# A change to a kernel

A Trainium2 kernel in raw Bass. Each change is traced through the code before it is run; then its result is given, and at the end why.

## The inputs

From the reference program:

~~~python
D_MODEL = 1024
BATCH = 1
SEQ = 256
DEPTH = 1
GRID_W = 64
CTX_LEN = 256
RMS_EPS = 1e-6
D_MIX = 2 * D_MODEL
HEAD_DIM = 64
SSD_WIDTH = D_MIX // 2
SSD_HEADS = SSD_WIDTH // HEAD_DIM
SSD_GROUPS = 4
SSD_HPG = SSD_HEADS // SSD_GROUPS
SSD_STATE = 128
SSD_CONV = 5
SSD_CHUNK = 128
SSD_CONV_DIM = SSD_WIDTH + 2 * SSD_GROUPS * SSD_STATE
HY_WIDTH = D_MIX - SSD_WIDTH
HY_HEADS = HY_WIDTH // HEAD_DIM
HY_ORDER = 2
HY_SHORT = 3
HY_EMB = 33
HY_BANDS = (HY_EMB - 1) // 2
HY_HIDDEN = 64
HY_TARGET = 1e-2
HY_FAST_DECAY = 0.3
HY_SLOW_DECAY = 1.5
HY_MAX_DECAY = math.log(HY_TARGET) / HY_FAST_DECAY
HY_MIN_DECAY = math.log(HY_TARGET) / HY_SLOW_DECAY
PEER_HEADS = 8
PEER_KEYS = 128
PEER_EXPERTS = PEER_KEYS * PEER_KEYS
PEER_TOPK = 16
PEER_DKEY = 256
PEER_BLOCK = 128
OFF_XBC = SSD_WIDTH
OFF_DT = OFF_XBC + SSD_CONV_DIM
OFF_HY = OFF_DT + 2 * SSD_HEADS
D_IN_PROJ = OFF_HY + (HY_ORDER + 1) * HY_WIDTH
DEPTH_2 = 2
CHUNK = 64
D_MIX_2 = D_MODEL
A_HEADS = 6
A_HEAD_DIM = 64
def setup_inputs(seed=0):
    out = dict(first_inputs(seed))
    for name, value in second_inputs(seed + 1).items():
        if name != "x":
            out[name + "_2"] = value
    return out
def setup_inputs(seed=0):
    import zlib
    import numpy as np
    out = dict(_drawn_inputs(seed))
    spreads = {}
    factors = {'ssd_d': 3.331,
     'ssd_norm': 3.019,
     'a_w_up_2': 7.981,
     'a_ln_b_2': 3.832,
     'a_v_down_2': 4.089,
     'a_v_up_2': 4.314,
     'c_ln_g_2': 3.414,
     'c_ln_b_2': 12.549}
    for name, (base, spread) in spreads.items():
        noise = np.random.default_rng([zlib.crc32(name.encode()), seed]).standard_normal(out[name].shape)
        drawn = base * np.exp(spread * noise) if base else spread * noise
        out[name] = jnp.asarray(drawn.astype(out[name].dtype))
    for name, factor in factors.items():
        out[name] = (out[name] * factor).astype(out[name].dtype)
    return out
~~~

## The kernel

This version passes the check below. Parts that the changes do not touch are left out, as marked.

~~~python
import math
from contextlib import ExitStack
import numpy as np
import concourse.bass as bass
from concourse import mybir
ACT = mybir.ActivationFunctionType
ALU = mybir.AluOpType
F32 = mybir.dt.float32
F32R = mybir.dt.float32r
I32 = mybir.dt.int32
U32 = mybir.dt.uint32
AX_X = mybir.AxisListType.X
P = 128
D = 1024
KD = D // P
T = 256
TT = T // P
EPS = 1e-6
BANK = 512
HEADS, HD, GROUPS, HPG, NSTATE = 16, 64, 4, 4, 128
# ... lines 21 to 32 left out
AH, AW = 6, 384
# ... lines 34 to 37 left out
BQK, BNOPE, BROPE, BV, BHEADS = 96, 64, 32, 64, 6
BQL, BKVL = 256, 128
B_COLS = BQL + BKVL + BROPE
CG, CGD, CW = 4, 64, 256
C_COLS = 2 * CW
CH = 64
NCH = T // CH
FD, FE, NE = 2816, 3584, 8
# ... lines 46 to 52 left out
    at, out = 0, {}
# ... lines 54 to 60 left out
        self.cols, self.ident, self.ones, self.zero = cols, ident, ones, zero
    def col(self, name, first=0, number=None):
        at, n = COL[name]
        return self.cols[:, at + first:at + (first + number if number else n)]
class Chain:
    def __init__(self, engine, semaphore, base=0):
        self.engine, self.semaphore, self.base, self.n = engine, semaphore, base, 0
    def tick(self, ins):
        self.n += 1
        return ins.then_inc(self.semaphore, 1)
    def settle(self):
        self.engine.wait_ge(self.semaphore, self.base + self.n)
    def link(self, ins):
        self.tick(ins)
        self.settle()
class Stage:
    def __init__(self, nc, name):
        self.nc, self.name, self.stack, self.sems = nc, name, ExitStack(), []
    def __enter__(self):
        self.stack.__enter__()
        return self
    def __exit__(self, *error):
        self.stack.__exit__(*error)
        if not error[0]:
            self.nc.clear_and_free_semaphores(self.sems)
            self.nc.all_engine_barrier()
    def sb(self, name, shape, dtype=F32):
        return self.stack.enter_context(self.nc.sbuf_tensor(f"{self.name}_{name}", shape, dtype))
    def ps(self, name, shape, dtype=F32):
        return self.stack.enter_context(self.nc.psum_tensor(f"{self.name}_{name}", shape, dtype))
    def sem(self, name):
        s = self.nc.alloc_semaphore(f"{self.name}_{name}")
        self.sems.append(s)
        return s
def stage_constants(nc, k, cols, ident):
    with Stage(nc, "const") as st:
        loaded, made = st.sem("loaded"), st.sem("made")
        with nc.Block() as block:
            @block.sync
            def _(sp):
                sp.dma_start(k.cols[:], cols).then_inc(loaded, 16)
                sp.dma_start(k.ident[:], ident).then_inc(loaded, 16)
                sp.wait_ge(loaded, 32)
            @block.vector
            def _(dve):
                dve.memset(k.ones[:], 1.0).then_inc(made, 1)
                dve.memset(k.zero[:], 0.0).then_inc(made, 1)
                dve.wait_ge(made, 2)
ROUND = 1.5 * 2 ** 23
TWO_PI = (6.28125, 0.0019350051879882812, 3.0199159819074e-07)
def stage_front(nc, k, x, ctx, w_mod, b_mod, sel, w_tiles, w_z, w_dt, zposT, w1, w2, w3, decay, dft, spectra,
                x_tok, oT, fT, hT_hi, hT_lo, g1bc, g2bc, modT, xbcT, hyT, z_tok, dtT, tables):
    RING, SPLIT, GROUP = 8, 3, 4
# ... lines 114 to 126 left out
        sb, ps, sem = st.sb, st.ps, st.sem
        w = sb("w", [P, RING, D])
        wh, wl = sb("wh", [P, SPLIT, D], F32R), sb("wl", [P, SPLIT, D], F32R)
# ... lines 130 to 137 left out
        sq = early[:, 1024:2048]
# ... lines 139 to 145 left out
        hs, hd = (filt[:, 0], filt[:, 1]), (filt[:, 2], filt[:, 3])
# ... lines 147 to 149 left out
        pm = [ps(f"pm{n}", [P, BANK]) for n in range(2)]
        pc, pt = ps("pc", [P, BANK]), ps("pt", [P, BANK])
# ... lines 152 to 156 left out
        w_loaded = [sem(f"w_loaded{j}") for j in range(RING)]
# ... lines 158 to 162 left out
        squared, mean_ready, root_ready, xn_ready, t_psum, t_read, mod_used, pm_read, col_psum, col_ready, gate_psum, gate_ready = (sem(n) for n in (
            "squared", "mean_ready", "root_ready", "xn_ready", "t_psum", "t_read", "mod_used", "pm_read", "col_psum", "col_ready",
            "gate_psum", "gate_ready"))
        scale_ready, hh_ready, hl_ready, hi_ready, lo_ready, done, tap_ready, conv_ready, silu_done, z_ready, ch = (sem(n) for n in (
            "scale_ready", "hh_ready", "hl_ready", "hi_ready", "lo_ready", "done", "tap_ready", "conv_ready", "silu_done", "z_ready", "chain"))
# ... lines 168 to 570 left out
    RING = 4
    LAST = TT * (GROUPS - 1)
    with Stage(nc, "ssd") as st:
        sb, ps, sem = st.sb, st.ps, st.sem
        dtb, dskip, loaded = (tables[n] for n in ("dtb", "dskip", "loaded"))
# ... lines 576 to 591 left out
        sq = sb("sq", [P, H4])
        ss, ms, rt, rs = (sb(n, [P, TT * GROUPS]) for n in ("ss", "ms", "rt", "rs"))
        bank = [ps(f"p{n}", [P, BANK]) for n in range(RING)]
        pg, py, po = ps("pg", [P, BANK]), ps("py", [P, BANK]), ps("po", [P, 2, BANK])
# ... lines 596 to 604 left out
        squared, mean_ready, root_ready, o_ready, o_psum, o_read, ch = (sem(n) for n in (
            "squared", "mean_ready", "root_ready", "o_ready", "o_psum", "o_read", "chain"))
        with nc.Block() as block:
            @block.sync
            def _(sp):
                sp.dma_start(tr[:], tri).then_inc(tri_loaded, 16)
                sp.dma_start(nrm[:], norm.rearrange("a h -> (a h)").partition_broadcast(P)).then_inc(nrm_loaded, 16)
# ... lines 612 to 926 left out
        sb, ps, sem = st.sb, st.ps, st.sem
# ... lines 928 to 938 left out
        xn, sq, tmp = xg[:, 0], tb, ta
        sc = sb("sc", [P, KD])
        xss, xms, xrt, xrs = sb("xss", [P, TT, 2]), sb("xms", [P, TT]), sb("xrt", [P, TT]), sb("xrs", [P, TT])
# ... lines 942 to 944 left out
        pm = pU
        F_loaded, G_loaded = [sem(f"F_loaded{o}") for o in range(2)], [sem(f"G_loaded{o}") for o in range(2)]
        h_loaded = [sem(f"h_loaded{s}") for s in range(4)]
        b_loaded, n_loaded, t_psum, t_read, u_psum, u_read, prod_ready, y_psum, y_done = (sem(n) for n in (
            "b_loaded", "n_loaded", "t_psum", "t_read", "u_psum", "u_read", "prod_ready", "y_psum", "y_done"))
        squared, mean_ready, root_ready, o_ready, o_psum, o_read, ch = (sem(n) for n in (
            "squared", "mean_ready", "root_ready", "o_ready", "o_psum", "o_read", "chain"))
        x_loaded, ws_loaded, mix_psum, x_ready, x_squared, x_mean, x_root, xn_ready, n_psum, n_read_dve, n_read_act = (sem(n) for n in (
            "x_loaded", "ws_loaded", "mix_psum", "x_ready", "x_squared", "x_mean", "x_root", "xn_ready", "n_psum", "n_read_dve", "n_read_act"))
        wc_loaded = [sem(f"wc_loaded{h}") for h in range(2)]
        PIECES = [(a, h) for a in range(TT) for h in range(2)]
# ... lines 956 to 1048 left out
                def normed(a):
                    pe.wait_ge(xn_ready, a + 1)
                    for n in range(2):
                        if a:
                            pe.wait_ge(n_read_dve if n == 0 else n_read_act, a)
                        for j in range(4):
                            kd = 4 * n + j
                            i = pe.transpose(pA[n][:, j * P:(j + 1) * P], xn[:, a, kd * P:(kd + 1) * P], k.ident[:])
                        i.then_inc(n_psum, 1)
# ... lines 1058 to 1189 left out
                def added(n):
                    a, h = PIECES[n]
                    hs = slice(h * BANK, (h + 1) * BANK)
                    dve.wait_ge(mix_psum, n + 1)
                    if n:
                        dve.wait_ge(x_ready, n)
                    c.link(dve.tensor_tensor(tmp[:], pm[a][:, h], gate[:, hs], ALU.mult))
                    dve.tensor_tensor(x_tok[:, a, hs], x_tok[:, a, hs], tmp[:], ALU.add).then_inc(x_ready, 1)
# ... lines 1198 to 1223 left out
        c.link(dve.scalar_tensor_tensor(out=x, in0=turns, scalar=-part, in1=x, op0=ALU.mult, op1=ALU.add))
LOWEST = -3.0e38
def stage_project_norm(nc, k, name, x_tok, outT, scale=None, modT=None, w=None, srcT=None, gate=None, out_tok=None, row=None, xn=None, x_src=None):
    kt = w.shape[2] if w is not None else 0
    with Stage(nc, name) as st:
        sb, ps, sem = st.sb, st.ps, st.sem
        ws = sb("w", [P, 2, kt, BANK]) if kt else None
        tmp = sb("tmp", [P, BANK])
        xn = sb("xn", [P, TT, D]) if xn is None else xn
        sq = sb("sq", [P, D])
        sc = sb("sc", [P, KD])
        rowt = sb("row", [P, D]) if row is not None else None
        ss, ms, rt, rs = (sb(n, [P, TT]) for n in ("ss", "ms", "rt", "rs"))
        pm = ps("pm", [P, TT, 2, BANK])
        pt = ps("pt", [P, 2, BANK])
        w_loaded, mix_psum, x_ready, squared, mean_ready, root_ready, xn_ready, t_psum, t_read, loaded, x_loaded, ch = (sem(n) for n in (
            "w_loaded", "mix_psum", "x_ready", "squared", "mean_ready", "root_ready", "xn_ready", "t_psum", "t_read", "loaded", "x_loaded", "chain"))
        with nc.Block() as block:
            @block.sync
            def _(sp):
                for h in range(2 if kt else 0):
                    sp.dma_start(ws[:, h], w[h]).then_inc(w_loaded, 16)
                    if h == 0 and x_src is not None:
                        sp.dma_start(x_tok[:], x_src.rearrange("b (a p) d -> p (b a) d", p=P)).then_inc(x_loaded, 16)
                    sp.wait_ge(w_loaded, 16 * (h + 1))
                if row is not None:
                    sp.dma_start(rowt[:], row.partition_broadcast(P)).then_inc(loaded, 16)
# ... lines 1251 to 1268 left out
            def _(act):
                if kt:
                    act.wait_ge(x_ready, 2 * TT)
                for a in range(TT):
                    if a:
                        act.wait_ge(squared, a)
                    act.activation(sq[:], x_tok[:, a], ACT.Square, accum_out=ss[:, a:a + 1]).then_inc(squared, 1)
                act.wait_ge(mean_ready, 1)
                act.activation(rt[:], ms[:], ACT.Sqrt).then_inc(root_ready, 1)
# ... lines 1278 to 1324 left out
def stage_route(nc, k, wq, u, subkT, iota, fT, fh, fl, stash, G, stored, us, u_loaded, vs, values, v_loaded):
    RING, NQ = 4, 2 * PH
# ... lines 1327 to 1334 left out
    SPLIT = [n for n in range(COLUMNS) if n not in WHOLE]
# ... lines 1336 to 1341 left out
        sb, ps, sem = st.sb, st.ps, st.sem
        st.sems += u_loaded
        uh, ul = sb("uh", [P, 2, KD, P], F32R), sb("ul", [P, 2, KD, P], F32R)
# ... lines 1345 to 1347 left out
        S, S2 = (big[:, n:n + 2048].rearrange("p (n k) -> p n k", k=PK) for n in (4096, 6144))
# ... lines 1349 to 1360 left out
        loaded, fh_ready, f_ready, uh_ready, ul_ready, s_psum, s_out, r_psum, r_read, r_free = (sem(n) for n in (
            "loaded", "fh_ready", "f_ready", "uh_ready", "ul_ready", "s_psum", "s_out", "r_psum", "r_read", "r_free"))
        gt_ready, ex_ready, e_ready, e_psum, e_read, a_ready, b_ready, g_psum, g_read, ch = (sem(n) for n in (
            "gt_ready", "ex_ready", "e_ready", "e_psum", "e_read", "a_ready", "b_ready", "g_psum", "g_read", "chain"))
        with nc.Block() as block:
            @block.sync
            def _(sp):
                def load(n):
                    if n - RING in WHOLE:
                        sp.wait_ge(s_psum, n - RING + 1)
                    elif n >= RING:
                        sp.wait_ge(ul_ready, NUMBER[n - RING] + 1)
                    sp.dma_start(us[:, n % RING], wq[n] if n < NQ else u[n - NQ]).then_inc(u_loaded[n % RING], 16)
                sp.dma_start(sk[:], subkT.rearrange("s d n -> d s n")).then_inc(loaded, 16)
                sp.dma_start(io[:], iota).then_inc(loaded, 16)
                for n in range(RING, COLUMNS):
                    load(n)
                for n in range(RING):
                    sp.dma_start(vs[:, n], values[:, n, :]).then_inc(v_loaded[n], 16)
            @block.gpsimd
            def _(pool):
                for c in range(T // GATE_RUN):
                    pool.wait_ge(g_read, (c + 1) * RUN)
                    pool.dma_start(G[c], tiles[c % 2]).then_inc(stored[c % 2], 16)
# ... lines 1385 to 1600 left out
def stage_experts(nc, k, u, v, vs, v_loaded, fh, fl, stash, G, stored, g2bc, x_tok, row, inverse):
    RING, NJ, STEP = 4, PK, 8
    with Stage(nc, "exp") as st:
        st.sems += stored
        sb, ps, sem = st.sb, st.ps, st.sem
        st.sems += v_loaded
        us = sb("us", [P, RING, KD, P])
        gs = sb("gs", [P, 2, T // GATE_RUN, 4, GATE_RUN])
        uh, vh = sb("uh", [P, 2, KD, P], F32R), sb("vh", [P, RING, D], F32R)
        ul, vl = sb("ul", [P, 2, KD, P], F32R), sb("vl", [P, RING, D], F32R)
        ge, at = sb("ge", [P, 2, T]), sb("at", [P, T])
        ah, al = sb("ah", [P, RING, T], F32R), sb("al", [P, RING, T], F32R)
        rowt, sq = sb("row", [P, D]), us[:, 0].rearrange("p k n -> p (k n)")
# ... lines 1614 to 1619 left out
        row_loaded, x_ready, squared, mean_ready, root_ready, normed, z_squared, z_mean, z_root = (sem(n) for n in (
            "row_loaded", "x_ready", "squared", "mean_ready", "root_ready", "normed", "z_squared", "z_mean", "z_root"))
        u_loaded, g_loaded = [sem(f"u_loaded{j}") for j in range(RING)], [sem(f"g_loaded{j}") for j in range(2)]
        uh_ready, ul_ready, vh_ready, vl_ready, s_psum, ge_ready, at_ready, v_used, ch = (sem(n) for n in (
            "uh_ready", "ul_ready", "vh_ready", "vl_ready", "s_psum", "ge_ready", "at_ready", "v_used", "chain"))
        NB, NE_ = NJ // STEP, EARLY // STEP
        AHEAD, AHEAD_V = 2, RING
# ... lines 1627 to 1790 left out
                def added(a, h):
                    hs = slice(h * BANK, (h + 1) * BANK)
                    if (a, h) == (TT - 1, 1):
                        dve.wait_ge(v_used, AHEAD_V + NJ)
                    else:
                        dve.wait_ge(o_psum, 2 * a + h + 1)
                    if a or h:
                        dve.wait_ge(x_ready, 2 * a + h)
                    c.link(dve.tensor_tensor(ge[:].rearrange("p a t -> p (a t)"), pO[:, a, h], g2bc[:, hs], ALU.mult))
                    dve.tensor_tensor(x_tok[:, a, hs], x_tok[:, a, hs], ge[:].rearrange("p a t -> p (a t)"), ALU.add).then_inc(x_ready, 1)
# ... lines 1801 to 1830 left out
def stage_norm_z(nc, k, l, x_tok, inverse, scale, w_a, w_b, w_c, up, v_down, v_up, pair_ones, masks, q_g, kv_g, zaT, zb, zc, vfirst, pre):
    RING, AHEAD, WIDE_AHEAD = 4, 2, 4
# ... lines 1833 to 1840 left out
    with Stage(nc, f"z{l}") as st:
# ... lines 1842 to 1879 left out
        with nc.Block() as block:
# ... lines 1881 to 1901 left out
            def _(pool):
                pool.wait_ge(hl_ready, KD // 2)
                pool.memset(rst[:], 1.0).then_inc(zeroed, 1)
                for n in ("AT", "BT", "KT", "RT", "VT"):
                    pool.memset(pre[n][:], 0.0).then_inc(zeroed, 1)
                pool.wait_ge(zeroed, 1)
                pool.memset(chunks(rst[:])[:, :, 0:1], 0.0).then_inc(zeroed, 1)
            @block.tensor
            def _(pe):
# ... lines 1911 to 1967 left out
                for u, (what, kd) in enumerate(UNITS):
                    pe.wait_ge(bl_ready, u + 1)
                    for a in range(TT):
                        ts = slice(a * P, (a + 1) * P)
                        dst = pc[:, a] if what else pb[:, a, 0:B_COLS]
# ... lines 1973 to 1982 left out
            def _(act):
# ... lines 1984 to 2010 left out
                def kept():
                    act.wait_ge(up_read, AT)
                    act.wait_ge(ka_ready, 1)
                    for j in range(AT):
                        i = act.activation(t2[:, j], aa[:, j], ACT.Identity, scale=k.col(f"ka{l}", j, 1), bias=omka[:, j:j + 1])
                    i.then_inc(kx_scale, 1)
# ... lines 2017 to 2197 left out
def stage_mixers(nc, k, l, w_uq, w_ukv, pos, invf, head_g, b_out_g, amask,
# ... lines 2199 to 2206 left out
    with Stage(nc, f"rw{l}") as st:
# ... lines 2208 to 2240 left out
        sq = sb("mla_sq", [P, AW])
# ... lines 2242 to 2245 left out
        lg, lb, cg = (sb(f"gm_{n}", [P, CW]) for n in ("lg", "lb", "og"))
# ... lines 2247 to 2276 left out
        with nc.Block() as block:
# ... lines 2278 to 2295 left out
            def _(pe):
# ... lines 2297 to 2346 left out
                def values(h):
# ... lines 2348 to 2351 left out
                    hs = slice(h * BV, (h + 1) * BV)
# ... lines 2353 to 2564 left out
            def _(dve):
# ... lines 2566 to 2580 left out
                def side():
# ... lines 2582 to 2633 left out
                    dve.tensor_scalar(y2[:], y1[:], 1.0 / CW, EPS, ALU.mult, ALU.add).then_inc(q["g_ymean_ready"], 1)
# ... lines 2635 to 2698 left out
                dve.tensor_scalar(f2[:], f1[:], 1.0 / AW, EPS, ALU.mult, ALU.add).then_inc(q["m_omean_ready"], 1)
# ... lines 2700 to 2723 left out
                def centre(p):
# ... lines 2725 to 2732 left out
                    dve.tensor_scalar(st2[:, m], st2[:, m], 1.0 / HD, GN_EPS, ALU.mult, ALU.add).then_inc(q["mean_ready"], 1)
                def normal(p):
                    m = slice(p * NCH, (p + 1) * NCH)
                    dve.wait_ge(q["root_ready"], p + 1)
                    c.link(dve.reciprocal(st4[:, m], st3[:, m]))
# ... lines 2738 to 2740 left out
                def gated(p):
# ... lines 2742 to 2745 left out
                                                        op0=ALU.mult, op1=ALU.add))
                    c.settle()
                    c.tick(dve.tensor_tensor(oT[:, p], e1[:, p], g[:, p], ALU.mult))
                dve.wait_ge(q["bonus_psum"], 1)
                for j in range(AT):
                    c.tick(dve.tensor_tensor(kkb[:, j], BONUS[j], vx[:, j], ALU.mult))
                c.settle()
                for j in range(AT):
                    c.tick(dve.tensor_scalar(kkb[:, j], kkb[:, j], k.col(f"lnb{l}", j, 1), None, ALU.add))
                c.settle()
                centre(0)
                centre(1)
                normal(0)
                centre(2)
                normal(1)
                gated(0)
                normal(2)
# ... lines 2763 to 2893 stand in the diff
        pt = [ps(f"pt{n}", [P, BANK]) for n in range(2)]
        mix_psum, x_ready, squared, mean_ready, root_ready, xn_ready, t_psum, t_read_dve, t_read_act, ch = (sem(n) for n in (
            "mix_psum", "x_ready", "squared", "mean_ready", "root_ready", "xn_ready", "t_psum", "t_read_dve", "t_read_act", "chain"))
        split = sem("split")
        if choice:
# ... lines 2899 to 2907 stand in the diff
                sp.dma_start(rowt[:], row.partition_broadcast(P)).then_inc(row_loaded, 16)
                if dense:
                    for j in range(dense["RING"]):
                        for src, dst, done in dense["loads"][j]:
                            sp.dma_start(dst, src).then_inc(done, 16)
                if choice:
                    for dst, src in choice["loads"]:
                        sp.dma_start(dst, src).then_inc(choice["loaded"], 16)
                    for a in range(TT):
                        sp.wait_ge(xn_ready, a + 1)
                        sp.dma_start(choice["tokens"][a * P:(a + 1) * P], xn[:, a]).then_inc(choice["tokens_stored"], 16)
            @block.tensor
            def _(pe):
                def turned(a):
                    pe.wait_ge(xn_ready, a + 1)
                    for n in range(2):
                        if a and dense:
                            pe.wait_ge(t_read_dve, 2 * (a - 1) + n + 1)
                        elif a:
                            pe.wait_ge(t_read_dve if n == 0 else t_read_act, a)
                        for j in range(4):
                            kd = 4 * n + j
                            i = pe.transpose(pt[n][:, j * P:(j + 1) * P], xn[:, a, kd * P:(kd + 1) * P], k.ident[:])
                        i.then_inc(t_psum, 1)
                pe.wait_ge(w_loaded, 32)
                for n, (a, h) in enumerate(PIECES):
                    ts = slice(a * P, (a + 1) * P)
                    if n:
                        pe.wait_ge(ol_ready, a + 1)
                    for kd in range(KD):
# ... lines 2938 to 2947 stand in the diff
                if choice:
                    pe.wait_ge(choice["loaded"], 16 * len(choice["loads"]))
                    pe.wait_ge(t_read_dve, 1)
                    pe.wait_ge(t_read_act, 1)
                    for kd in range(KD):
                        i = pe.matmul(pl[:], hT[:, kd, 0:P], choice["rw"][:, kd], start=kd == 0, stop=kd == KD - 1)
                    i.then_inc(l_psum, 1)
                turned(1)
            @block.scalar
            def _(act):
                def kept(a):
                    if dense:
                        for n in range(2):
                            act.wait_ge(t_psum, 2 * a + n + 1)
                            act.activation(dense["hh"][:, 4 * n:4 * n + 4, a * P:(a + 1) * P], pt[n][:].rearrange("p (j t) -> p j t", t=P), ACT.Copy).then_inc(t_read_act, 1)
                        return
                    act.wait_ge(t_psum, 2 * a + 2)
                    act.activation(hT[:, 4:KD, a * P:(a + 1) * P], pt[1][:].rearrange("p (j t) -> p j t", t=P), ACT.Copy).then_inc(t_read_act, 1)
                def tokens(a):
# ... lines 2967 to 2989 stand in the diff
                    if n == 2:
                        kept(0)
                kept(1)
            @block.vector
            def _(dve):
                c = Chain(dve, ch)
                def added(n):
                    a, h = PIECES[n]
                    hs = slice(h * BANK, (h + 1) * BANK)
                    dve.wait_ge(mix_psum, n + 1)
                    dve.tensor_tensor(x_tok[:, a, hs], pm[a][h][:], x_tok[:, a, hs], ALU.add).then_inc(x_ready, 1)
                def normed(a):
                    dve.wait_ge(squared, 2 * a + 2)
                    c.link(dve.tensor_tensor(xms[:, a:a + 1], xss[:, a, 0:1], xss[:, a, 1:2], ALU.add))
                    dve.tensor_scalar(xms[:, a:a + 1], xms[:, a:a + 1], 1.0 / D, EPS, ALU.mult, ALU.add).then_inc(mean_ready, 1)
                    dve.wait_ge(root_ready, a + 1)
                    c.link(dve.reciprocal(xrs[:, a:a + 1], xrt[:, a:a + 1]))
                    dve.wait_ge(x_ready, 2 * a + 2)
                    dve.wait_ge(row_loaded, 16)
                    dve.scalar_tensor_tensor(out=xn[:, a], in0=x_tok[:, a], scalar=xrs[:, a:a + 1], in1=rowt[:],
                                             op0=ALU.mult, op1=ALU.mult).then_inc(xn_ready, 1)
                def kept(a):
                    if dense:
                        for n in range(2):
                            dve.wait_ge(t_read_act, 2 * a + n + 1)
                            dve.tensor_tensor(dense["hl"][:, 4 * n:4 * n + 4, a * P:(a + 1) * P], pt[n][:].rearrange("p (j t) -> p j t", t=P),
                                              dense["hh"][:, 4 * n:4 * n + 4, a * P:(a + 1) * P], ALU.subtract).then_inc(t_read_dve, 1)
                        return
                    dve.wait_ge(t_psum, 2 * a + 1)
                    dve.tensor_copy(hT[:, 0:4, a * P:(a + 1) * P], pt[0][:].rearrange("p (j t) -> p j t", t=P)).then_inc(t_read_dve, 1)
                def tokens(a):
                    ts = slice(a * P, (a + 1) * P)
                    dve.wait_ge(oh_ready, a + 1)
                    dve.tensor_tensor(ol[:, :, ts], oT[:, :, ts], oh[:, :, ts], ALU.subtract).then_inc(ol_ready, 1)
# ... lines 3024 to 3030 stand in the diff
                    chunk(n)
# ... lines 3032 to 3042 stand in the diff
                    dve.tensor_tensor(dense["ul"][:, 0], dense["us"][:, 0], dense["uh"][:, 0], ALU.subtract)
                kept(0)
                added(3)
                normed(1)
                if choice:
                    dve.wait_ge(l_psum, 1)
                    dve.tensor_copy(choice["lg"][:, 0], pl[:])
                kept(1)
def stage_moe(nc, k, choice, w, hT, xn, x_tok, rows, out):
    KINDS, UNITS = 3, 4
    GATE, UP, DOWN = range(KINDS)
    GROUPS = FE // BANK
    EXTRA = (2 * T - 1) // (P + 1)
    PASSES = NE + EXTRA
    COLS = PASSES + 1
    COUNT = COLS
# ... lines 3059 to 3064 left out
    AT_UNIT = {what: n * UNITS for n, what in enumerate(ORDER)}
    with Stage(nc, "moe") as st:
        sb, ps, sem = st.sb, st.ps, st.sem
# ... lines 3068 to 3076 left out
        st.sems += [choice["loaded"], choice["tokens_stored"]]
        tokens, tokens_stored = choice["tokens"], choice["tokens_stored"]
        hrow, gidx, gidx_ready, h_loaded = sb("hrow", [P, D]), sb("gidx", [P, 1], U32), sem("gidx_ready"), sem("h_loaded")
        rw, tid, io, tr, lg = (choice[n] for n in ("rw", "tid", "io", "tr", "lg"))
# ... lines 3081 to 3092 left out
        l_psum, d_ready, e_ready, g_ready, rank_psum, slot_ready, meta_ready = (sem(n) for n in (
            "l_psum", "d_ready", "e_ready", "g_ready", "rank_psum", "slot_ready", "meta_ready"))
        hi_ready, lo_ready, used, silu_ready, prod_ready, t_psum, ah_ready, al_ready = (sem(n) for n in (
# ... lines 3096 to 3101 left out
        y_ready, y_stored, pg_ready, gather_psum, hEh_ready, h_ready, ch, ch2 = (sem(n) for n in (
# ... lines 3103 to 3112 left out
        with nc.Block() as block:
# ... lines 3114 to 3147 left out
            def _(pe):
                for kd in range(KD):
                    i = pe.matmul(pX[:, 0, 0:NE], hT[:, kd, P:2 * P], rw[:, kd], start=kd == 0, stop=kd == KD - 1)
                i.then_inc(l_psum, 1)
# ... lines 3152 to 3202 left out
                def down(p, g):
                    pe.wait_ge(al_ready, p * GROUPS + g + 1)
                    for u in range(UNITS):
                        n = AT_UNIT[DOWN, g] + u
                        pe.wait_ge(lo_ready, AHEAD_LO + p * PASS + n + 1)
                        for h in range(2):
                            hs = slice(h * BANK, (h + 1) * BANK)
# ... lines 3210 to 3247 left out
            def _(act):
# ... lines 3249 to 3266 left out
                def turned(p, g):
                    act.wait_ge(t_psum, p * GROUPS + g + 1)
                    act.activation(ah[:], pT[:], ACT.Copy).then_inc(ah_ready, 1)
# ... lines 3270 to 3325 left out
            def _(dve):
# ... lines 3327 to 3406 left out
                def turned(p, g):
                    dve.wait_ge(ah_ready, p * GROUPS + g + 1)
                    dve.tensor_tensor(al[:], pT[:].rearrange("p (b t) -> p b t", t=P), ah[:], ALU.subtract).then_inc(al_ready, 1)
# ... lines 3410 to 3459 left out
                def last(p):
# ... lines 3461 to 3468 left out
                    for n, (a, h) in enumerate(OUTPUTS):
                        hs = slice(h * BANK, (h + 1) * BANK)
# ... lines 3471 to 3473 left out
def stage_ffn(nc, k, wg, wu, wd, x_tok, inverse, early):
    NS, RING = wg.shape[0], 4
    NB = (NS - 1) // RING
    AHEAD = 2
    with Stage(nc, "dense") as st:
        sb, ps, sem = st.sb, st.ps, st.sem
        us, ds, uh, ul, hh, hl, u_loaded, d_loaded = (early[n] for n in ("us", "ds", "uh", "ul", "hh", "hl", "u_loaded", "d_loaded"))
        st.sems += u_loaded + d_loaded
        dh, dl = sb("dh", [P, 2, D], F32R), sb("dl", [P, 2, D], F32R)
        sq = sb("sq", [P, D])
# ... lines 3484 to 3489 left out
        uh_ready, ul_ready, dh_ready, dl_ready, s_psum, sg_ready, at_ready, d_used, x_ready, ch = (sem(n) for n in (
# ... lines 3491 to 3498 left out
        with nc.Block() as block:
            @block.sync
            def _(sp):
                def load(n, j):
                    n = bass.ds(n, 1)
                    sp.dma_start(us[:, j, 0], wg[n].rearrange("a p k n -> (a p) k n")).then_inc(u_loaded[j], 16)
                    sp.dma_start(us[:, j, 1], wu[n].rearrange("a p k n -> (a p) k n")).then_inc(u_loaded[j], 16)
                    sp.dma_start(ds[:, j], wd[n].rearrange("a p n -> (a p) n")).then_inc(d_loaded[j], 16)
                def refill(i, j):
                    sp.wait_ge(ul_ready, (i - 1) * RING + j + 1)
                    sp.wait_ge(dl_ready, (i - 1) * RING + j + 1)
                    load(i * RING + j, j)
                with sp.Fori(1, NB) as i:
                    for j in range(RING):
                        refill(i, j)
                for n in range(NB * RING, NS):
                    refill(NB, n - NB * RING)
            @block.tensor
            def _(pe):
# ... lines 3518 to 3531 left out
                def step(i, j, last):
# ... lines 3533 to 3537 left out
                    for a in range(TT):
                        ts = slice(a * P, (a + 1) * P)
                        for h in range(2):
                            hs = slice(h * BANK, (h + 1) * BANK)
# ... lines 3542 to 3549 left out
            def _(act):
# ... lines 3551 to 3566 left out
                for n in range(2 * TT):
                    hs = slice(n % 2 * BANK, (n % 2 + 1) * BANK)
# ... lines 3569 to 3575 left out
            def _(dve):
# ... lines 3577 to 3596 left out
                for n in range(2 * TT):
                    a, hs = n // 2, slice(n % 2 * BANK, (n % 2 + 1) * BANK)
# ... lines 3599 to 3681 left out
def second_arrays(i, tiles):
# ... lines 3683 to 3685 left out
    row, col_ = np.arange(P)[:, None] % CH, np.arange(P) % CH
# ... lines 3687 to 3722 left out
def build(nc, a, out):
    with ExitStack() as whole:
        def keep(stack, name, shape, side=None):
            return stack.enter_context(nc.sbuf_tensor(name, shape, F32, side=side))
# ... lines 3727 to 3733 left out
        oT, vfirst = keep(carried, "oT2", [P, KD, T], "right"), keep(carried, "vfirst", [P, AT, T], "right")
        for l in range(2):
            second_layer(nc, k, l, a, keep, carried, x_tok, inverse, oT, vfirst, out)
def first_block(nc, k, a, keep, x_tok, inverse):
    with ExitStack() as block, ExitStack() as seam:
        g2bc, fT = keep(block, "g2bc", [P, D]), keep(block, "fT", [P, KD, T])
        with ExitStack() as mixer:
            g1bc, modT, oT = keep(mixer, "g1bc", [P, D]), keep(mixer, "modT", [P, 6 * KD, 2]), keep(mixer, "oT", [P, 2 * KD, T])
            ring_loaded = [nc.alloc_semaphore(f"key_ring_loaded{n}") for n in range(4)]
            with ExitStack() as inputs, ExitStack() as ssd_in:
# ... lines 3744 to 3751 left out
                tables["loaded"] = nc.alloc_semaphore("ssd_tables")
                with ExitStack() as normed:
                    hT_hi, hT_lo = (normed.enter_context(nc.sbuf_tensor(n, [P, KD, 2 * T], F32R)) for n in ("hT_hi", "hT_lo"))
                    stage_front(nc, k, a["x"], a["ctx"], a["w_mod"], a["b_mod"], a["sel"], a["w_tiles"], a["w_z"], a["w_dt"], a["zposT"],
                                a["hy_w1"], a["hy_w2"], a["hy_w3"], a["decay"], a["dft"], a["spectra"], x_tok, oT, fT, hT_hi, hT_lo,
                                g1bc, g2bc, modT, xbcT, hyT, z_tok, dtT, tables)
                stage_ssd(nc, k, tables, a["ssd_norm"], a["tri"], xbcT, z_tok, dtT, x_tok,
                          fT[:].rearrange("p a t -> p (a t)").rearrange("p (l n) -> p l n", l=TT), oT)
                ssd_in.close()
                ring = keep(seam, "key_ring", [P, 4, KD, P], "right")
                stage_tail(nc, k, a["hy_filt_bias"], a["hy_norm"], a["dft"], a["dftT"], a["spectra"], hyT, oT,
                           a["x"], a["w_out"], g1bc, modT, x_tok, fT, ring, ring_loaded, a["wq"])
# ... lines 3764 to 3772 left out
def second_layer(nc, k, l, a, keep, carried, x_tok, inverse, oT, vfirst, out):
    g = {n[:-1]: v for n, v in a.items() if n.endswith(str(l))}
    heads = ExitStack()
    w_loaded = nc.alloc_semaphore(f"w_out_loaded{l}")
    with ExitStack() as mixer:
# ... lines 3778 to 3784 left out
        w_out = shared[:, 0:2 * KD * BANK].rearrange("p (h k n) -> p h k n", h=2, k=KD)
        stage_mixers(nc, k, l, g["w_uq"], g["w_ukv"], a["positions"], a["invf"],
                     g["head_g"], g["b_out_g"], a["amask"], g["wsT"], a["tri"], g["c_ln_g"], g["c_ln_b"], g["c_out_g"],
                     zaT, zb, zc, vfirst, oT, pre, shared, g["w_out"], w_out, w_loaded)
    with ExitStack() as ffn:
        if l:
            hT, dense = keep(ffn, f"hTf{l}", [P, KD, T]), None
        else:
            hT, RING = None, 4
            dense = {"RING": RING, "us": keep(ffn, "dense_us", [P, RING, 2, KD, P]), "ds": keep(ffn, "dense_ds", [P, RING, D])}
            dense |= {n: ffn.enter_context(nc.sbuf_tensor(f"dense_{n}", [P, 2, 2, KD, P], F32R)) for n in ("uh", "ul")}
            dense |= {n: ffn.enter_context(nc.sbuf_tensor(f"dense_{n}", [P, KD, T], F32R)) for n in ("hh", "hl")}
            dense |= {f"{n}_loaded": [nc.alloc_semaphore(f"dense_{n}_loaded{j}") for j in range(RING)] for n in "ud"}
            dense["loads"] = [[(a[f"dense_{n}"][j:j + 1].rearrange("a p k n -> (a p) k n"), dense["us"][:, j, b], dense["u_loaded"][j]) for b, n in enumerate("gu")]
                              + [(a["dense_d"][j:j + 1].rearrange("a p n -> (a p) n"), dense["ds"][:, j], dense["d_loaded"][j])] for j in range(RING)]
        xn = keep(ffn, f"xnf{l}", [P, TT, D])
        choice = None
        if l:
            choice = {"rw": keep(ffn, "choice_rw", [P, KD, NE]), "tid": keep(ffn, "choice_tid", [P, 1]), "io": keep(ffn, "choice_io", [P, P]),
                      "tr": keep(ffn, "choice_tr", [P, P]), "lg": keep(ffn, "choice_lg", [P, TT, NE]), "loaded": nc.alloc_semaphore("choice_loaded"),
# ... lines 3805 to 3811 stand in the diff
        else:
            carried.close()
            stage_moe(nc, k, choice, a["moe_w"], hT, xn, x_tok, a["moe_rows"], out)
def kernel(**inputs):
    import concourse.bacc as bacc
    from concourse.bass_utils import run_bass_kernel_spmd
    nc = bacc.Bacc("TRN2", target_bir_lowering=False, num_devices=1)
    arrays, args = {}, {}
    for name, a in host_arrays(inputs).items():
        a = np.ascontiguousarray(a)
        arrays[f"in_{name}"] = a
        args[name] = nc.dram_tensor(f"in_{name}", a.shape, mybir.dt.from_np(a.dtype), kind="ExternalInput").ap()
    out = nc.dram_tensor("out", (1, T, D), F32, kind="ExternalOutput").ap()
    args["moe_tokens"] = nc.dram_tensor("moe_tokens", (T, D), F32).ap()
    args["moe_rows"] = nc.dram_tensor("moe_rows", (T + P, D), F32).ap()
    args["spectra"] = nc.dram_tensor("spectra", (8, P, 2 * BANK), F32).ap()
    args["gates"] = nc.dram_tensor("gates", (T // GATE_RUN, P, PK, GATE_RUN), F32).ap()
# ... lines 3829 to 3831 left out
~~~

## The check

Each version is built for the chip and then run in the instruction-level simulator with its race detector on. The run must end, and the outputs must be finite and agree with the reference within bounds. A version can fail by a data race, a semaphore race, a deadlock, NaN or inf, wrong values, a read of memory that it has not written, or a refusal by the build. The simulator fills memory that was never written with NaN and refuses most reads of bytes that still belong to an earlier tile.

## Change 1, to the kernel above

~~~diff
--- before.py
+++ after.py
@@ -2763,131 +2763,9 @@
                 gated(1)
                 gated(2)
                 c.settle()
-def stage_omix(nc, k, l, x_tok, oT, w, w_loaded, hT, xn, row, dense=None, choice=None):
-    with Stage(nc, f"omix{l}") as st:
-        sb, ps, sem = st.sb, st.ps, st.sem
-        sq = sb("sq", [P, BANK])
-        rowt, row_loaded = sb("row", [P, D]), sem("row_loaded")
-        xss, xms, xrt, xrs = sb("xss", [P, TT, 2]), sb("xms", [P, TT]), sb("xrt", [P, TT]), sb("xrs", [P, TT])
-        pm = [[ps(f"pm{a}{h}", [P, BANK]) for h in range(2)] for a in range(TT)]
-        pt = [ps(f"pt{n}", [P, BANK]) for n in range(2)]
-        mix_psum, x_ready, squared, mean_ready, root_ready, xn_ready, t_psum, t_read_dve, t_read_act, ch = (sem(n) for n in (
-            "mix_psum", "x_ready", "squared", "mean_ready", "root_ready", "xn_ready", "t_psum", "t_read_dve", "t_read_act", "chain"))
-        split = sem("split")
-        if choice:
-            pl, l_psum = ps("pl", [P, NE]), sem("l_psum")
-        PIECES = [(a, h) for a in range(TT) for h in range(2)]
-        with nc.Block() as block:
-            @block.sync
-            def _(sp):
-                sp.dma_start(rowt[:], row.partition_broadcast(P)).then_inc(row_loaded, 16)
-                if dense:
-                    for j in range(dense["RING"]):
-                        for src, dst, done in dense["loads"][j]:
-                            sp.dma_start(dst, src).then_inc(done, 16)
-                if choice:
-                    for dst, src in choice["loads"]:
-                        sp.dma_start(dst, src).then_inc(choice["loaded"], 16)
-                    for a in range(TT):
-                        sp.wait_ge(xn_ready, a + 1)
-                        sp.dma_start(choice["tokens"][a * P:(a + 1) * P], xn[:, a]).then_inc(choice["tokens_stored"], 16)
-            @block.tensor
-            def _(pe):
-                def turned(a):
-                    pe.wait_ge(xn_ready, a + 1)
-                    for n in range(2):
-                        if a and dense:
-                            pe.wait_ge(t_read_dve, 2 * (a - 1) + n + 1)
-                        elif a:
-                            pe.wait_ge(t_read_dve if n == 0 else t_read_act, a)
-                        for j in range(4):
-                            kd = 4 * n + j
-                            i = pe.transpose(pt[n][:, j * P:(j + 1) * P], xn[:, a, kd * P:(kd + 1) * P], k.ident[:])
-                        i.then_inc(t_psum, 1)
-                pe.wait_ge(w_loaded, 32)
-                for a, h in PIECES:
-                    for kd in range(KD):
-                        i = pe.matmul(pm[a][h][:], oT[:, kd, a * P:(a + 1) * P], w[:, h, kd], start=kd == 0, stop=kd == KD - 1)
-                    i.then_inc(mix_psum, 1)
-                    if (a, h) == (1, 0):
-                        turned(0)
-                if choice:
-                    pe.wait_ge(choice["loaded"], 16 * len(choice["loads"]))
-                    pe.wait_ge(t_read_dve, 1)
-                    pe.wait_ge(t_read_act, 1)
-                    for kd in range(KD):
-                        i = pe.matmul(pl[:], hT[:, kd, 0:P], choice["rw"][:, kd], start=kd == 0, stop=kd == KD - 1)
-                    i.then_inc(l_psum, 1)
-                turned(1)
-            @block.scalar
-            def _(act):
-                def kept(a):
-                    if dense:
-                        for n in range(2):
-                            act.wait_ge(t_psum, 2 * a + n + 1)
-                            act.activation(dense["hh"][:, 4 * n:4 * n + 4, a * P:(a + 1) * P], pt[n][:].rearrange("p (j t) -> p j t", t=P), ACT.Copy).then_inc(t_read_act, 1)
-                        return
-                    act.wait_ge(t_psum, 2 * a + 2)
-                    act.activation(hT[:, 4:KD, a * P:(a + 1) * P], pt[1][:].rearrange("p (j t) -> p j t", t=P), ACT.Copy).then_inc(t_read_act, 1)
-                if dense:
-                    act.wait_ge(dense["u_loaded"][0], 32)
-                    act.activation(dense["uh"][:, 0], dense["us"][:, 0], ACT.Copy).then_inc(split, 1)
-                for n, (a, h) in enumerate(PIECES):
-                    act.wait_ge(x_ready, n + 1)
-                    if n:
-                        act.wait_ge(squared, n)
-                    act.activation(sq[:], x_tok[:, a, h * BANK:(h + 1) * BANK], ACT.Square, accum_out=xss[:, a, h:h + 1]).then_inc(squared, 1)
-                    if h == 1:
-                        act.wait_ge(mean_ready, a + 1)
-                        act.activation(xrt[:, a:a + 1], xms[:, a:a + 1], ACT.Sqrt).then_inc(root_ready, 1)
-                    if (a, h) == (1, 0):
-                        kept(0)
-                kept(1)
-            @block.vector
-            def _(dve):
-                c = Chain(dve, ch)
-                def added(n):
-                    a, h = PIECES[n]
-                    hs = slice(h * BANK, (h + 1) * BANK)
-                    dve.wait_ge(mix_psum, n + 1)
-                    dve.tensor_tensor(x_tok[:, a, hs], pm[a][h][:], x_tok[:, a, hs], ALU.add).then_inc(x_ready, 1)
-                def normed(a):
-                    dve.wait_ge(squared, 2 * a + 2)
-                    c.link(dve.tensor_tensor(xms[:, a:a + 1], xss[:, a, 0:1], xss[:, a, 1:2], ALU.add))
-                    dve.tensor_scalar(xms[:, a:a + 1], xms[:, a:a + 1], 1.0 / D, EPS, ALU.mult, ALU.add).then_inc(mean_ready, 1)
-                    dve.wait_ge(root_ready, a + 1)
-                    c.link(dve.reciprocal(xrs[:, a:a + 1], xrt[:, a:a + 1]))
-                    dve.wait_ge(x_ready, 2 * a + 2)
-                    dve.wait_ge(row_loaded, 16)
-                    dve.scalar_tensor_tensor(out=xn[:, a], in0=x_tok[:, a], scalar=xrs[:, a:a + 1], in1=rowt[:],
-                                             op0=ALU.mult, op1=ALU.mult).then_inc(xn_ready, 1)
-                def kept(a):
-                    if dense:
-                        for n in range(2):
-                            dve.wait_ge(t_read_act, 2 * a + n + 1)
-                            dve.tensor_tensor(dense["hl"][:, 4 * n:4 * n + 4, a * P:(a + 1) * P], pt[n][:].rearrange("p (j t) -> p j t", t=P),
-                                              dense["hh"][:, 4 * n:4 * n + 4, a * P:(a + 1) * P], ALU.subtract).then_inc(t_read_dve, 1)
-                        return
-                    dve.wait_ge(t_psum, 2 * a + 1)
-                    dve.tensor_copy(hT[:, 0:4, a * P:(a + 1) * P], pt[0][:].rearrange("p (j t) -> p j t", t=P)).then_inc(t_read_dve, 1)
-                if dense:
-                    dve.wait_ge(split, 1)
-                    dve.tensor_tensor(dense["ul"][:, 0], dense["us"][:, 0], dense["uh"][:, 0], ALU.subtract)
-                added(0)
-                added(1)
-                normed(0)
-                added(2)
-                kept(0)
-                added(3)
-                normed(1)
-                if choice:
-                    dve.wait_ge(l_psum, 1)
-                    dve.tensor_copy(choice["lg"][:, 0], pl[:])
-                kept(1)
 def stage_omix_halves(nc, k, l, x_tok, oT, w, w_loaded, hT, xn, row, dense=None, choice=None):
     with Stage(nc, f"omix{l}") as st:
         sb, ps, sem = st.sb, st.ps, st.sem
-        sq = sb("sq", [P, BANK])
         rowt, row_loaded = sb("row", [P, D]), sem("row_loaded")
         xss, xms, xrt, xrs = sb("xss", [P, TT, 2]), sb("xms", [P, TT]), sb("xrt", [P, TT]), sb("xrs", [P, TT])
         pm = [[ps(f"pm{a}{h}", [P, BANK]) for h in range(2)] for a in range(TT)]
@@ -2899,9 +2777,10 @@
             pl, l_psum = ps("pl", [P, NE]), sem("l_psum")
         PIECES = [(0, 0), (0, 1), (1, 1), (1, 0)]
         CHUNKS = [(1, n) for n in range(KD // 2)] + [(0, n) for n in range(KD // 2)]
-        oh, ol = sb("oh", [P, KD, T], F32R), sb("ol", [P, KD, T], F32R)
-        wh, wl = sb("wh", [P, 2, KD, BANK], F32R), sb("wl", [P, 2, KD, BANK], F32R)
-        oh_ready, ol_ready, wh_ready, wl_ready = (sem(n) for n in ("oh_ready", "ol_ready", "wh_ready", "wl_ready"))
+        SLOTS = 5 if dense else KD
+        oh, ol = (dense["hh"], dense["hl"]) if dense else (sb("oh", [P, KD, T], F32R), sb("ol", [P, KD, T], F32R))
+        wh, wl = sb("wh", [P, SLOTS, 2, BANK], F32R), sb("wl", [P, SLOTS, 2, BANK], F32R)
+        oh_ready, ol_ready, wh_ready, wl_ready, w_used = (sem(n) for n in ("oh_ready", "ol_ready", "wh_ready", "wl_ready", "w_used"))
         with nc.Block() as block:
             @block.sync
             def _(sp):
@@ -2938,10 +2817,13 @@
                         if n == 0:
                             i = pe.matmul(pm[a][h][:], oT[:, kd, ts], w[:, h, kd], start=kd == 0, stop=kd == KD - 1)
                             continue
+                        at = CHUNKS.index((h, kd // 2))
                         if kd % 2 == 0:
-                            pe.wait_ge(wl_ready, CHUNKS.index((h, kd // 2)) + 1)
+                            pe.wait_ge(wl_ready, at + 1)
                         for x, (o, v) in enumerate(((oh, wh), (ol, wh), (oh, wl))):
-                            i = pe.matmul(pm[a][h][:], o[:, kd, ts], v[:, h, kd], start=kd == 0 and x == 0, stop=kd == KD - 1 and x == 2)
+                            i = pe.matmul(pm[a][h][:], o[:, kd, ts], v[:, at % SLOTS, kd % 2], start=kd == 0 and x == 0, stop=kd == KD - 1 and x == 2)
+                        if n == 2 and kd % 2 and kd < KD - 1:
+                            i.then_inc(w_used, 1)
                     i.then_inc(mix_psum, 1)
                     if n == 2:
                         turned(0)
@@ -2967,23 +2849,30 @@
                     act.activation(oh[:, :, a * P:(a + 1) * P], oT[:, :, a * P:(a + 1) * P], ACT.Copy).then_inc(oh_ready, 1)
                 def chunk(n):
                     h, c = CHUNKS[n]
-                    act.activation(wh[:, h, 2 * c:2 * c + 2], w[:, h, 2 * c:2 * c + 2], ACT.Copy).then_inc(wh_ready, 1)
+                    if n >= SLOTS:
+                        act.wait_ge(w_used, n - SLOTS + 1)
+                    act.activation(wh[:, n % SLOTS], w[:, h, 2 * c:2 * c + 2], ACT.Copy).then_inc(wh_ready, 1)
                 tokens(0)
                 act.wait_ge(w_loaded, 32)
                 for n in range(4):
                     chunk(n)
                 tokens(1)
                 for n, (a, h) in enumerate(PIECES):
-                    if n < 2:
+                    if n < 2 and not dense:
                         chunk(4 + 2 * n)
                         chunk(5 + 2 * n)
+                    elif n == 0 and dense:
+                        chunk(4)
+                    elif n == 2 and dense:
+                        for at in range(5, KD):
+                            chunk(at)
                     if n == 2 and dense:
                         act.wait_ge(dense["u_loaded"][0], 32)
                         act.activation(dense["uh"][:, 0], dense["us"][:, 0], ACT.Copy).then_inc(split, 1)
                     act.wait_ge(x_ready, n + 1)
                     if n:
                         act.wait_ge(squared, n)
-                    act.activation(sq[:], x_tok[:, a, h * BANK:(h + 1) * BANK], ACT.Square, accum_out=xss[:, a, h:h + 1]).then_inc(squared, 1)
+                    act.activation(xn[:, a, h * BANK:(h + 1) * BANK], x_tok[:, a, h * BANK:(h + 1) * BANK], ACT.Square, accum_out=xss[:, a, h:h + 1]).then_inc(squared, 1)
                     if n % 2:
                         act.wait_ge(mean_ready, a + 1)
                         act.activation(xrt[:, a:a + 1], xms[:, a:a + 1], ACT.Sqrt).then_inc(root_ready, 1)
@@ -3024,7 +2913,7 @@
                 def chunk(n):
                     h, c = CHUNKS[n]
                     dve.wait_ge(wh_ready, n + 1)
-                    dve.tensor_tensor(wl[:, h, 2 * c:2 * c + 2], w[:, h, 2 * c:2 * c + 2], wh[:, h, 2 * c:2 * c + 2], ALU.subtract).then_inc(wl_ready, 1)
+                    dve.tensor_tensor(wl[:, n % SLOTS], w[:, h, 2 * c:2 * c + 2], wh[:, n % SLOTS], ALU.subtract).then_inc(wl_ready, 1)
                 tokens(0)
                 dve.wait_ge(w_loaded, 32)
                 for n in range(4):
@@ -3032,11 +2921,12 @@
                 tokens(1)
                 added(0)
                 chunk(4)
-                chunk(5)
+                if not dense:
+                    chunk(5)
                 added(1)
                 normed(0)
-                chunk(6)
-                chunk(7)
+                for n in range(5 if dense else 6, KD):
+                    chunk(n)
                 added(2)
                 if dense:
                     dve.wait_ge(split, 1)
@@ -3805,7 +3695,7 @@
                       "tokens": a["moe_tokens"], "tokens_stored": nc.alloc_semaphore("choice_tokens_stored")}
             choice["loads"] = [(choice["rw"][:], a["router"]), (choice["tid"][:], a["iota"][0:1, :].rearrange("a p -> p a")),
                                (choice["io"][:], a["iota"]), (choice["tr"][:], a["tri"][:, 0])]
-        (stage_omix_halves if l else stage_omix)(nc, k, l, x_tok, oT, w_out, w_loaded, hT, xn, g["ffn_row"], dense, choice)
+        stage_omix_halves(nc, k, l, x_tok, oT, w_out, w_loaded, hT, xn, g["ffn_row"], dense, choice)
         heads.close()
         if l == 0:
             stage_ffn(nc, k, a["dense_g"], a["dense_u"], a["dense_d"], x_tok, inverse, dense)
~~~

### Trace

1. The hunks, in order.
 - `stage_omix` is removed whole.
 - In `stage_omix_halves`, `sq` (2,048 bytes a partition) is removed.
 - `SLOTS` is 5 when dense, else 8. `oh, ol` become `dense["hh"], dense["hl"]` when dense. `wh, wl` are reshaped to `[P, SLOTS, 2, BANK]`. Semaphore `w_used` is added.
 - PE names `at`, reads `v[:, at % SLOTS, kd % 2]` and increments `w_used` in piece 2.
 - ACT `chunk` gets a wait on `w_used` and slot indexing. The chunk order changes for dense. The Square output goes to `xn`.
 - DVE `chunk` gets slot indexing and its order changes.
 - The caller uses `stage_omix_halves` for both layers.

2. Removed function: does anything still name it? The only printed call was `(stage_omix_halves if l else stage_omix)`, now rewritten. The halves version already has the dense branches: the `dense["loads"]` DMAs, `kept` and `split`. Layer 0 now takes them for the first time.

3. Shapes. `wh[:, n % SLOTS]` is [128, 2, 512], and `w[:, h, 2 * c:2 * c + 2]` is [128, 2, 512]. The moving operand `v[:, at % SLOTS, kd % 2]` is [128, 512] F32R, and the stationary `o[:, kd, ts]` is [128, 128] F32R. `dense["hh"]` is `[P, KD, T]` F32R, identical to the replaced `oh`. One output is 512 fp32, one bank. The operands are legal.

4. Slot map for dense. CHUNKS is (1,0)…(1,3), (0,0)…(0,3), numbered 0 to 7. Slots are 0,1,2,3,4,0,1,2. Chunks 5, 6, 7 reuse slots 0, 1, 2. Their ACT waits are `w_used` ≥ 1, 2, 3. PE increments only with `n == 2 and kd % 2 and kd < KD - 1`, so at kd = 1, 3, 5: three increments, exactly the three needed.

5. Can a slot be overwritten while still read? PE pieces 1 and 2 (both h = 1) read chunks 0–3, and piece 2 is the later. The increment sits on the x = 2 matmul, `(oh, wl)` at odd kd, which is the last reader of that chunk's wh and wl. The Trainium skill's TensorE page says that matmuls start and complete in program order, so earlier readers are finished too. For `wl`, DVE waits `wh_ready` ≥ 6 before writing slot 0; that increment comes from ACT's chunk 5, which waited on `w_used` ≥ 1. DVE's own earlier read of `wh` slot 0 precedes `wl_ready` 1, then PE, then `w_used`. Both overwrites are ordered.

6. Does PE read the right generation? Piece 1 and piece 2 wait `wl_ready` 1..4. Piece 3 (a = 1, h = 0) waits 5, 6, 7, 8 at kd = 0, 2, 4, 6, reading slots 4, 0, 1, 2. No later chunk overwrites them. Slot 3 is never reused, so the missing increment at kd = 7 is not needed. That instruction gets `mix_psum` instead.

7. Deadlock, dense.
 - ACT: tokens(0), chunks 0–3, tokens(1), chunk 4, waits `x_ready` 1.
 - DVE: tokens(0), chunks 0–3, tokens(1), added(0) on `mix_psum` 1 (plain piece 0), chunk 4 on `wh_ready` 5, added(1) on `mix_psum` 2, normed(0).
 - normed(0) needs `squared` 2 and `root_ready` 1. ACT supplies both in trips 0 and 1, having needed `x_ready` 1 and 2 and, for `root_ready` 1, `mean_ready` 1, which normed(0) gives before it waits `root_ready` 1. Then DVE waits `wh_ready` 6.
 - ACT trip 2 starts chunks 5–7 needing `w_used` 1..3. PE piece 2 needs only `ol_ready` 2 and `wl_ready` 4, both already given.
 - DVE then does chunks 5–7 and added(2) on `mix_psum` 3, and waits `split`. ACT gives `split` after chunk 7, before its `x_ready` 3 wait.
 - PE's turned(0) needs `xn_ready` 1, given before chunk 5. Piece 3 needs `wl_ready` 8, given before added(2).
 - ACT squares trip 2 and runs kept(0) with `t_psum` 1 and 2. DVE kept(0) follows `t_read_act` 1 and 2, then added(3), normed(1).
 - ACT trip 3 needs `x_ready` 4, then `mean_ready` 2. kept(1) follows turned(1).
 No cycle appears.

8. Question: `hh` now holds oT's high part and later the normalised transpose. Does kept(0) destroy columns still in use? It writes columns 0–127 after `t_psum` 1. The last reader of columns 0–127 is piece 1, which precedes piece 2 and turned(0) on PE. Piece 3 may still run, but reads columns 128–255: disjoint bytes. The bounding ranges interleave, so this relies on exact byte tracking; the earlier version's tokens(1) likewise writes columns 128–255 while piece 1 may read columns 0–127, and that version passed. kept(1) writes 128–255 after `t_psum` 3, which is after piece 3. DVE's read of `oh` in tokens(a) precedes `ol_ready`, then PE, then `t_psum`. For `hl`, DVE waits `t_read_act`, itself after `t_psum`. At stage end hh and hl hold the two halves of the transposed `xn`, as `stage_ffn` takes them through `early`.

9. Square into `xn`. ACT writes `xn[:, a, hs]`; normed(a) later overwrites `xn[:, a]` after `squared` ≥ 2a + 2. Pieces 0 and 1 are a = 0, pieces 2 and 3 are a = 1, so counts 2 and 4 cover both halves. PE and the tokens DMA read only after `xn_ready`. Squares into a = 1 may run while PE reads a = 0: other bytes. The Square values are scrap; `xss` is the product used. It is written before any read.

10. Layer 1. SLOTS = 8, so `n >= SLOTS` never holds and `at % 8` is the identity. ACT issues chunks 4,5 then 6,7; DVE 4, 5, added(1), normed(0), 6, 7, as before. `w_used` rises to 3 with nobody waiting. Later PE `mix_psum` and `t_psum` increments are ordered behind it and are waited on before the stage ends.

11. PSUM for layer 0: four `pm` banks and two `pt` banks, six of eight. ACT reads `pt[n]` before DVE by `t_read_act`. PE reuses `pt[n]` after `t_read_dve`, at 2·0 + n + 1, i.e. 1 and 2. No bank is shared concurrently.

12. Space for layer 0, growth 38,912 bytes. Dense tensors: 32,768 + 16,384 + 32,768 + 16,384 + xn 8,192 = 106,496. Stage: wh and wl 40,960, row 4,096, statistics under 100. x_tok and oT at 8,192 each, vfirst 3,072 (AT·P = 384), and at least 32,768 for `shared`. The sum is about 203,800 of the usable space of about 212,800. `cols`, `ident`, `inverse` and the full size of `shared` are in omitted lines, so the total cannot be closed. Five slots and the borrowed hh/hl look cut to a budget, but that proves nothing.

13. Values. Layer 0's pieces 1–3 use high·high, low·high and high·low, leaving only the low·low term out. Piece 0 remains plain fp32. `start` occurs once per bank at kd 0, x 0, and `stop` at kd 7, x 2. Residual error is small against an fp32 product.

14. Weighing: no ordering or value fault was found. The riskiest access is chunk 5's write to slot 0, closed by `act.wait_ge(w_used, n - SLOTS + 1)`. The main remaining doubt is the SBUF total, which the printed lines leave open. The forecast is a pass.

Verdict before the run: it passes the check (chance of passing: 83 in 100).

### Result

The version passed the check. It also gave the right result on a Trainium2 chip.

## Why change 1 passed

A near version failed with a data race:

~~~text
RaceCondition: Single-core race (core 0)
READ(omix1_wh) without proper synchronization with prior op WRITE(omix1_wh) which is Activation instruction #1194, but this READ is only synchronized with Activation instructions through #1192.
Prior Instruction I-15080 : ACT Activation out=[dt.float32r@omix1_wh_set+6144:[[8192, 128], [1, 1024]]] in=[dt.float32@heads1_set+2048:[[9216, 128], [1, 1024]], 0, 1, 0] func=ActivationFunctionType.Copy  update:S[omix1_wh_ready]++1
[cut]
~~~

From that version to this one:

~~~diff
--- before.py
+++ after.py
@@ -2862,7 +2862,7 @@
                         chunk(4 + 2 * n)
                         chunk(5 + 2 * n)
-                    elif n == 0:
+                    elif n == 0 and dense:
                         chunk(4)
-                    elif n == 2:
+                    elif n == 2 and dense:
                         for at in range(5, KD):
                             chunk(at)
~~~

The place where it could most easily have broken is the shared ACT chunk order. Layer 0 has five slots and needs chunk 4 in trip 0 and chunks 5 to 7 in trip 2. Layer 1 has eight slots and has already issued all its chunks by trip 1. The guard `elif n == 2 and dense:` keeps the late chunks to layer 0. There, `act.wait_ge(w_used, n - SLOTS + 1)` holds the rewrites of slots 0, 1 and 2.

The near version had `elif n == 2:`. In layer 1, trip 2 fails `n < 2 and not dense` and so issues chunks 5, 6 and 7 again. With `SLOTS` at 8, `n >= SLOTS` is false, so these writes wait for no reader. The message fits: it names `omix1_wh` at offset 6144, which is 6 × 1024, slot 6, and source offset 2048, which is chunk (0, 2), number 6. Likely #1194 is the second chunk 6. DVE's `wh_ready` wait of 7 was met by the first copies, so it does not order the second. The reader is cut off: likely DVE's chunk 6 or PE's piece 3. The missing guard on `n == 0` changes nothing, since layer 1 takes the first branch there.

The rule is from the code and the message: a count met by the first write does not order a read against a repeated write. The near version on a chip: not run.

The trace in hindsight. The forecast was right. Steps 4 to 7 decided it, by counting three `w_used` increments against three waits and walking layer 0's order. Step 10 states layer 1's chunk order correctly but never tests trip 2 against the `and dense` guard, the one the near version lacks. Step 12 could not form the SBUF total, because of left-out lines; the pass settles that it fits. Step 8's reliance on exact byte tracking was inferred from the earlier version's pass; this pass is consistent with it.

To carry over. When one loop body serves two layers with different chunk schedules, walk every trip for each layer and check that each chunk is written once, since an `elif` after a compound condition also catches the trips that condition leaves out.
